# A change to a kernel

A Trainium2 kernel in raw Bass. Each change is traced through the code before it is run; then its result is given, and at the end why.

## The inputs

From the reference program:

~~~python
D_MODEL = 1024
BATCH = 1
SEQ = 256
DEPTH = 2
N_MEM = 256
RMS_EPS = 1e-6
MAX_POS_OFFSET = 1024
MASK_VALUE = -1e30
SSM_GROUPS = 32
SSM_GROUP_CH = 16
SSM_WIDTH = SSM_GROUPS * SSM_GROUP_CH
SSM_STATE = 64
MLA_HEADS = 8
MLA_Q_RANK = 512
MLA_KV_RANK = 256
MLA_NOPE = 64
MLA_ROPE = 32
MLA_V = 64
MLA_WIDTH = MLA_HEADS * MLA_V
ROPE_THETA = 10000.0
Q_BLOCK = 128
HG_HEADS = 4
HG_DK = 128
HG_DV = 128
HG_WIDTH = HG_HEADS * HG_DK
HG_CHUNK = 64
X_HEADS = 4
X_HEAD_DIM = 128
X_WIDTH = X_HEADS * X_HEAD_DIM
D_FF = -(-(8 * D_MODEL) // (3 * 256)) * 256
N_BRANCH = 3
IN_SPLITS = [SSM_WIDTH, MLA_Q_RANK, MLA_KV_RANK, MLA_ROPE,
             HG_HEADS * HG_DK, HG_HEADS * HG_DK, HG_HEADS * HG_DV, HG_HEADS * HG_DV,
             N_BRANCH * D_MODEL]
D_IN = sum(IN_SPLITS)
HEAD_DIM = 64
A_HEADS = 8
A_KV = 1
A_WINDOW = 128
A_QBLOCK = 128
B_HEADS = 8
B_KV = 2
CMP_LEN = 32
CMP_STRIDE = 16
CMP_HIDDEN = 256
SLC_LEN = 64
SLC_TOPN = 8
WIN_LEN = 512
B_QBLOCK = 128
C_HEADS = 16
def setup_inputs(seed=0):
    out = dict(first_inputs(seed))
    for name, value in second_inputs(seed + 1).items():
        if name != "x":
            out[name + "_2"] = value
    return out
def setup_inputs(seed=0):
    import zlib
    import numpy as np
    out = dict(_drawn_inputs(seed))
    spreads = {}
    factors = {'ssm_lam_re': 64.0,
     'ssm_lam_im': 3.712,
     'ssm_b_re': 5.275,
     'ssm_b_im': 5.169,
     'ssm_c_re': 5.256,
     'ssm_c_im': 5.194,
     'ssm_log_step': 3.943,
     'mla_q_norm': 8.0,
     'mla_kv_norm': 4.61,
     'norm_cross': 7.441,
     'norm_mem': 4.862,
     'b_ada_2': 8.0,
     'norm_g_2': 8.0,
     'a_sinks_2': 22.211,
     'cmp_pe_k_2': 8.0,
     'cmp_w1_k_2': 5.437,
     'cmp_w2_k_2': 5.116,
     'cmp_pe_v_2': 8.0,
     'final_g_2': 7.38}
    for name, (base, spread) in spreads.items():
        noise = np.random.default_rng([zlib.crc32(name.encode()), seed]).standard_normal(out[name].shape)
        drawn = base * np.exp(spread * noise) if base else spread * noise
        out[name] = __import__('jax').numpy.asarray(drawn.astype(out[name].dtype))
    for name, factor in factors.items():
        out[name] = (out[name] * factor).astype(out[name].dtype)
    return out
~~~

## The kernel

This version passes the check below. Parts that the changes do not touch are left out, as marked.

~~~python
from contextlib import ExitStack
import itertools
import math
import numpy as np
import concourse.bass as bass
from concourse import mybir
F32 = mybir.dt.float32
I32 = mybir.dt.int32
U8 = mybir.dt.uint8
ALU = mybir.AluOpType
ACT = mybir.ActivationFunctionType
AXX = mybir.AxisListType.X
P = 128
# ... lines 14 to 23 left out
SSM_W, QR, KVR, ROPE = 512, 512, 256, 32
# ... lines 25 to 48 left out
PROBS = LAG + 2
RING = 8
WORK_BANKS = 6
def shape_constants():
# ... lines 53 to 79 left out
    at, cols, n = {}, [], 0
    for name, a in parts.items():
        at[name] = (n, n + a.shape[1])
# ... lines 83 to 90 left out
_, CONST_AT, _ = shape_constants()
NCONST = max(b for _, b in CONST_AT.values())
ROWS = {}
for _name, _n in (("mix", 8), ("cross", 8), ("mem", 8), ("ffn", 8), ("qn", 4), ("kvn", 2), ("gn", 1),
                  ("d", 4), ("lre", 16), ("lim", 16), ("lb0", 4), ("lb1", 4), ("c", 8), ("b_ada", 24)):
    ROWS[_name] = (sum(n for _, n in ROWS.values()), _n)
# ... lines 97 to 99 left out
        self.at = {n: first + i for i, n in enumerate(names)}
# ... lines 101 to 121 left out
    def evacuated(self, eng, name):
        n = self.at[name]
        eng.wait_ge(self.free[n % len(self.free)], n // len(self.free) + 1)
    def release(self, ins, name):
        ins.then_inc(self.free[self.at[name] % len(self.free)], 1)
class Ring:
    def __init__(self, pieces, landed, done, ring):
        self.pieces, self.landed, self.done, self.ring = pieces, landed, done, ring
        self.at = {p[0]: i for i, p in enumerate(pieces)}
        assert len(self.at) == len(pieces)
    def start(self, eng, n):
        _, src, kt, cols, _, _ = self.pieces[n]
# ... lines 134 to 136 left out
        else:
            half = cols // 2
            eng.dma_start(dst[:, :, 0:half], src[0]).then_inc(self.landed[n % RING], 16)
            eng.dma_start(dst[:, :, half:cols], src[1]).then_inc(self.landed[n % RING], 16)
# ... lines 141 to 154 left out
    def arrived(self, eng, key):
# ... lines 156 to 158 left out
        _, _, kt, cols, _, _ = self.pieces[n]
# ... lines 160 to 171 left out
class Chain:
    def __init__(self, eng, step):
        self.eng, (self.sem, self.count) = eng, step
    def __call__(self, ins):
        ins.then_inc(self.sem, 1)
        self.count[0] += 1
        self.eng.wait_ge(self.sem, self.count[0])
class Attention:
    def __init__(self, units, jobs, ojobs, sems, probs, turned, stats, ident, base=0):
        self.u, self.jobs, self.ojobs = units, jobs, ojobs
        self.negmax_ready, self.rows_ready = sems
        self.probs, self.turned, self.stats, self.ident = probs, turned, stats, ident
        self.steps = len(units) + LAG + 1
# ... lines 185 to 188 left out
    def pe(self, nc, pe, i, between):
# ... lines 190 to 198 left out
        if 0 <= i - LAG < len(self.u):
            j = i - LAG
            u = self.u[j]
            b = self.jobs.begin(pe, f"{u['name']} turned")
# ... lines 203 to 209 left out
        if 0 <= i - LAG - 1 < len(self.u):
# ... lines 211 to 216 left out
            self.jobs.evacuated(pe, f"{u['name']} turned")
# ... lines 218 to 220 left out
            for s, v in enumerate(vs):
                n = v.shape[0]
                t0 = P if s and u["keys"][0] <= P else 0
                ins = nc.tensor.matmul(b[:, t0:S], v, self.turned[0:n, j % 2, s, t0:S],
# ... lines 225 to 227 left out
    def act(self, nc, act, i):
        if 0 <= i - LAG < len(self.u):
            j = i - LAG
            u = self.u[j]
            b = self.jobs.full(act, f"{u['name']} turned")
            n = min(P, u["keys"][0])
            ins = nc.scalar.activation(self.turned[0:n, j % 2, 0, :], b[0:n, 0:S], ACT.Copy)
            if u["keys"][1] > P:
                t0 = P if u["keys"][0] <= P else 0
                ins = nc.scalar.activation(self.turned[:, j % 2, 1, t0:S], b[:, S + t0:2 * S], ACT.Copy)
            self.jobs.release(ins, f"{u['name']} turned")
# ... lines 239 to 250 left out
    def dve(self, nc, dve, link, i):
        if i < len(self.u):
# ... lines 253 to 260 left out
            if u["keys"][0] == u["keys"][1]:
                n = u["keys"][0]
                ins = nc.vector.tensor_reduce(most, b.rearrange("p (t k) -> p t k", t=TT)[:, :, 0:n], AXX, ALU.max,
                                              negate=scaled)
            else:
                for t in range(TT):
                    ins = nc.vector.tensor_reduce(most[:, t:t + 1], b[:, t * S:t * S + u["keys"][t]], AXX, ALU.max,
# ... lines 268 to 275 left out
        if 0 <= i - 1 < len(self.u):
# ... lines 277 to 284 left out
            for t in range(TT):
                row = self.probs[:, (i - 1) % PROBS, t, 0:u["keys"][t]]
                if u.get("gate") is not None:
                    ins = nc.vector.tensor_scalar(row, row, inv[:, t:t + 1], u["gate"][:, t:t + 1], ALU.mult, ALU.mult)
                else:
                    ins = nc.vector.tensor_scalar(row, row, inv[:, t:t + 1], None, ALU.mult)
# ... lines 291 to 298 left out
class PairAttention:
    def __init__(self, units, jobs, ojobs, sems, psum, scratch, stats, ident, base=0):
        self.u, self.jobs, self.ojobs, self.psum = units, jobs, ojobs, psum
        self.negmax_ready, self.rows_ready = sems
        self.probs, self.turned = scratch
        self.stats, self.ident, self.base = stats, ident, base
        self.steps = len(units) + PAIR_LAG + 1
# ... lines 306 to 308 left out
    def row(self, i, h, t, n):
        at = 768 * (i % (PAIR_LAG + 1)) + (128 * h if t == 0 else 256 + 256 * h)
        return self.probs[:, at:at + n]
    def column(self, i, s):
        at = 768 * (i % 2) + 512 * s
        return self.turned[:, at:at + (256 if s else 512)].rearrange("p (h t) -> p h t", h=2)
# ... lines 315 to 328 left out
    def outputs(self, nc, pe, j):
# ... lines 330 to 334 left out
        for s in range(len(vs)):
            self.jobs.evacuated(pe, f"{u['name']} turned {s}")
        if "v_wait" in u:
            u["v_wait"](pe)
        for s, v in enumerate(vs):
# ... lines 340 to 345 left out
    def scores(self, nc, pe, which):
# ... lines 347 to 351 left out
        for at in range(last + 1):
            for group in [which] if at else [(i,) for i in which]:
                for t in range(TT):
                    for i, h in itertools.product(group, range(2)):
# ... lines 356 to 361 left out
    def turn(self, nc, pe, j):
        u = self.u[j]
        for s in range(-(-u["keys"][1] // P)):
            b = self.jobs.begin(pe, f"{u['name']} turned {s}")
# ... lines 366 to 368 left out
            for h in range(2):
                for t in range(TT):
                    if u["keys"][t] > s * P:
                        at = h * S + t * P if s == 0 else h * P
                        ins = nc.tensor.transpose(b[0:n, at:at + P],
                                                  self.row(j, h, t, u["keys"][t])[:, s * P:s * P + n], self.ident)
# ... lines 375 to 380 left out
    def copies(self, nc, act, j):
        u = self.u[j]
        for s in range(-(-u["keys"][1] // P)):
            b = self.jobs.full(act, f"{u['name']} turned {s}")
# ... lines 385 to 388 left out
            self.jobs.release(ins, f"{u['name']} turned {s}")
    def exponentials(self, nc, act, i):
# ... lines 391 to 393 left out
        for h in range(2):
# ... lines 395 to 397 left out
            for t in range(TT):
                n = u["keys"][t]
                ins = nc.scalar.activation(self.row(i, h, t, n), b[:, t * S:t * S + n], ACT.Exp,
# ... lines 401 to 403 left out
    def dve(self, nc, dve, link, i, before_store=None):
# ... lines 405 to 412 left out
    def maxima(self, nc, dve, link, i):
# ... lines 414 to 423 left out
        for view, heads in views:
            if u["keys"][0] == u["keys"][1]:
                n = u["keys"][0]
                ins = nc.vector.tensor_reduce(most[:, heads], view.rearrange("p h (t k) -> p h t k",
                                                                             t=TT)[:, :, :, 0:n],
                                              AXX, ALU.max, negate=True)
            else:
                for t in range(TT):
                    ins = nc.vector.tensor_reduce(most[:, heads, t], view[:, :, t * S:t * S + u["keys"][t]], AXX,
# ... lines 433 to 440 left out
    def rows_normed(self, nc, dve, link, i):
# ... lines 442 to 450 left out
        for h in range(2):
            for t in range(TT):
                row = self.row(i, h, t, u["keys"][t])
                if u.get("gate") is not None:
                    ins = nc.vector.tensor_scalar(row, row, inv[:, h, t:t + 1], u["gate"](h)[:, t:t + 1], ALU.mult,
                                                  ALU.mult)
                else:
                    ins = nc.vector.tensor_scalar(row, row, inv[:, h, t:t + 1], None, ALU.mult)
# ... lines 459 to 468 left out
def pair_jobs(units, fill=None):
    names = []
    for i in range(len(units) + PAIR_LAG + 1):
        if i < len(units):
            names += [f"{units[i]} scores {n}" for n in range(2)]
        if 0 <= i - PAIR_LAG < len(units):
            u = units[i - PAIR_LAG]
            names += [f"{u} turned {s}" for s in range(1 if u.endswith("cmp") else 2)]
        names += [x for x in (fill or {}).get(i, []) if not x.startswith(("tanh", "part"))]
    return names
def tensor_helpers(nc, pe, jobs, ojobs, ring, m):
# ... lines 480 to 489 left out
    def sum_squares_after(name, source, squares, before, summed, nth, outputs, between=None):
# ... lines 491 to 495 left out
        pe.wait_ge(summed, nth)
# ... lines 497 to 502 left out
    def transposed(name, pieces, c0, src, kt, widths=(P, P), ready=None, tile_ready=None,
# ... lines 504 to 509 left out
        for n, width in enumerate(widths):
# ... lines 511 to 519 left out
    def natural(name, pieces, src, kt, tiles, c0=0, width=512):
        b = jobs.begin(pe, name)
        w = [ring.arrived(pe, p) for p in pieces]
        for n, t in enumerate(tiles):
# ... lines 524 to 536 left out
    def ada(layer, n):
        b = jobs.begin(pe, f"ada{layer}{n}")
        w = [ring.arrived(pe, f"ada{layer}{n}.{h}") for h in range(2)]
# ... lines 540 to 544 left out
    def ada_turned(layer, n):
        b = ojobs.begin(pe, f"ada{layer}{n} turned")
        jobs.evacuated(pe, f"ada{layer}{n}")
        for i in range(4):
            ins = nc.tensor.transpose(b[:, i * P:(i + 1) * P], m["ada_rows"][(6 * layer + n) % ADA_SLOTS][:, i * P:(i + 1) * P],
                                      ident)
        ins.then_inc(ojobs.done, 1)
    return close, sum_squares, sum_squares_after, transposed, natural, sum_summed, ada, ada_turned
def ada_store(V, dve, link, m, ojobs, layer, n):
    name = f"ada{layer}{n} turned"
    b = ojobs.full(dve, name).rearrange("p (i s k) -> p i s k", i=4, s=4)
    ojobs.release(V.tensor_reduce(m["ada_sum"], b[:, :, :, 0], AXX, ALU.add), name)
    ojobs.evacuated(dve, name)
# ... lines 558 to 563 stand in the diff
    link(V.scalar_tensor_tensor(out=t, in0=r, scalar=-0.5 / n, in1=r, op0=ALU.mult, op1=ALU.mult))
    link(V.scalar_tensor_tensor(out=t, in0=total, scalar=n * EPS, in1=t, op0=ALU.add, op1=ALU.mult))
    return V.scalar_tensor_tensor(out=r, in0=t, scalar=1.5, in1=r, op0=ALU.add, op1=ALU.mult)
def add_squares(V, dve, link, squares, summed, pair, before):
# ... lines 568 to 576 left out
def attention_jobs(units, fill=None):
    names = []
    for i in range(len(units) + LAG + 1):
# ... lines 580 to 582 left out
        if 0 <= i - LAG < len(units):
            names.append(f"{units[i - LAG]} turned")
# ... lines 585 to 623 left out
ADA_SLOTS = 5
# ... lines 625 to 628 left out
def layer_plan(layer, before):
# ... lines 630 to 649 left out
    for _, turned, scored, fill in MLA_VISITS:
        names += [f"{MLA_UNITS[i]} turned {s}" for i in turned for s in range(2)]
# ... lines 652 to 657 left out
    names += [f"ada{l}{n}" for l, n in ADA_GAP[layer]]
# ... lines 659 to 661 left out
def layer_o_plan(layer):
    names = ["square latents", "hg out 0", "hg out 1", "ssm out 0", "ssm out 1"] + [f"mla heads{c}" for c in range(4)]
    names += ["square xc", "mem heads0", "mem heads1", "square xf"]
    return names + [f"ada{l}{n} turned" for l, n in ADA_GAP[layer]]
def layer_pieces(a, layer):
    out = []
    def piece(key, w, k0, kt, c0, cols, last, of=layer):
        source = [w[of, k0 * P:(k0 + kt) * P, c0:c0 + cols].rearrange("(k p) n -> p k n", p=P)]
        out.append((key, source, kt, cols, last, 1))
    def wide(key, w, c0, cols, last, of=layer):
        for h in range(2):
            piece(f"{key}.{h}", w, 4 * h, 4, c0, cols, last, of)
# ... lines 674 to 713 left out
    for l, n in ADA_GAP[layer]:
        wide(f"ada{l}{n}", a["w_ada_2"], 512 * n, 512, f"ada{l}{n}", l)
# ... lines 716 to 721 left out
def load_rows(eng, layer, a, m, rows_in):
    rows = m["rows"]
    def row(name, src):
        at, n = ROWS[name]
        eng.dma_start(rows[at:at + n, :], src).then_inc(rows_in, 16)
    vec = "(a p) -> a p"
    row("mix", a["norm_mix"][layer].rearrange(vec, p=P))
    row("cross", a["norm_cross"][layer].rearrange(vec, p=P))
    row("mem", a["norm_mem"][layer].rearrange(vec, p=P))
    row("ffn", a["norm_ffn"][layer].rearrange(vec, p=P))
    row("qn", a["mla_q_norm"][layer].rearrange(vec, p=P))
    row("kvn", a["mla_kv_norm"][layer].rearrange(vec, p=P))
    row("gn", a["hg_g_norm"][layer].rearrange(vec, p=P))
    row("d", a["ssm_d"][layer].rearrange("(i g) h -> i (g h)", g=8))
    row("lre", a["ssm_lam_re"][layer].rearrange("(j g) p -> j (g p)", g=2))
    row("lim", a["ssm_lam_im"][layer].rearrange("(j g) p -> j (g p)", g=2))
    row("lb0", a["hg_lb"][0].rearrange(vec, p=P))
    row("lb1", a["hg_lb"][1].rearrange(vec, p=P))
    row("c", a["c_2"][0].rearrange(vec, p=P))
    row("b_ada", a["b_ada_2"][layer].rearrange(vec, p=P))
# ... lines 742 to 747 left out
    param(braw[:, 0], a["ssm_b_re"][layer].rearrange("(j g) p h -> (g p) j h", g=2))
    param(braw[:, 1], a["ssm_b_im"][layer].rearrange("(j g) p h -> (g p) j h", g=2))
    param(craw[:, 0], a["ssm_c_re"][layer].rearrange("(i g) h p -> (g h) i p", g=8))
    param(craw[:, 1], a["ssm_c_im"][layer].rearrange("(i g) h p -> (g h) i p", g=8))
# ... lines 752 to 758 stand in the diff
    psum = m["psum"]
    jobs, ojobs, ring = books[layer]
    jobs_before = books[layer - 1][0] if layer else None
    const, ident, ones = m["const"], m["const"]("ident"), m["const"]("ones")
    xT, hT, memT, par, sm = m["xT"], m["hT"], m["memT"], m["par"][layer], m["small"]
# ... lines 764 to 786 left out
    X = [QKr[:, 2048 + 1024 * i:3072 + 1024 * i] for i in range(2)]
# ... lines 788 to 806 left out
    probs, turned = m["probs"], m["turned"]
# ... lines 808 to 810 left out
    def col(name, i=0, n=1):
        at, _ = ROWS[name]
        return par[:, at + i:at + i + n]
# ... lines 814 to 879 left out
        at = down_half(half, g)
# ... lines 881 to 890 left out
    for c in range(MLA_H // 2):
        def strip(h, width, c=c):
            at = width * ((2 * c + h) % (P // width))
            return slice(at, at + width)
        mla_units.append(dict(
            name=MLA_UNITS[c], keys=(P, S), wait=lambda pe: None, v_wait=lambda pe: jobs.evacuated(pe, "mv1"),
            parts=[(lambda h, t, c=c, strip=strip: qN[strip(h, NOPE), c, t * P:(t + 1) * P],
                    lambda h, n, c=c, strip=strip: kN[strip(h, NOPE), c, 0:n]),
                   (lambda h, t, c=c, strip=strip: qR[strip(h, ROPE), c // 2, t * P:(t + 1) * P],
                    lambda h, n, strip=strip: krope[strip(h, ROPE), 0:n])],
# ... lines 901 to 919 left out
    mem = Attention(mem_units, jobs, ojobs, att_sems, probs, turned, m["stats"], ident,
                    base=layer * UNITS + len(mla_units))
    @block.tensor
    def _(pe):
        (close, sum_squares, sum_squares_after, transposed, natural, sum_summed, ada,
         ada_turned) = tensor_helpers(nc, pe, jobs, ojobs, ring, m)
# ... lines 926 to 941 left out
        def turned_in(name, src, which, times=1):
            for c in which:
# ... lines 944 to 946 left out
                for _, i, t in itertools.product(range(times), range(2), range(TT)):
# ... lines 948 to 985 left out
        for n, part in enumerate(("re", "im")):
            b = jobs.begin(pe, f"bT {part}")
# ... lines 988 to 991 left out
        for n, part in enumerate(("re", "im")):
            b = jobs.begin(pe, f"cT {part}")
# ... lines 994 to 1005 left out
        def early_job(name):
# ... lines 1007 to 1009 left out
            for i, p in enumerate(PRODUCTS[job]):
# ... lines 1011 to 1045 left out
        def level_job(level):
# ... lines 1047 to 1050 left out
            for h in range(HG_H):
# ... lines 1052 to 1058 left out
                else:
                    for t, g in itertools.product(range(TT), range(2)):
# ... lines 1061 to 1108 left out
        def ssm_out(i):
# ... lines 1110 to 1112 left out
            for nth, (w, by, part) in enumerate(((0, 0, 0), (2, 1, 1), (1, 1, 0), (1, 0, 1))):
                for n in range(GROUP):
                    at = slice(32 * n, 32 * n + 32)
                    ins = nc.tensor.matmul(ssm_out.bank[at, (i % 2) * S:(i % 2) * S + S], cT[:, w, i, at],
                                           products[(2 * i + n // 2) % 3][by][:, n % 2, part, :],
# ... lines 1118 to 1204 left out
        for outputs, turned, scored, names in MLA_VISITS:
# ... lines 1206 to 1286 left out
        for part in ADA_GAP[layer]:
# ... lines 1288 to 1342 left out
    def _(act):
        link = Chain(act, act_step)
        def squares(residual=None):
# ... lines 1346 to 1384 left out
        nc.scalar.activation(step, par[:, NROWS:NROWS + NPAIR], ACT.Exp).then_inc(sig["step_ready"], 1)
# ... lines 1386 to 1519 left out
        for _, turned, scored, _ in MLA_VISITS:
# ... lines 1521 to 1590 left out
    def _(pool):
        pool.wait_ge(sig["rows_in"], 16 * NROWS_IN)
        if layer:
            jobs_before.full(pool, "params")
        nc.gpsimd.tensor_copy(srows.rearrange("j (g p) -> j g p", g=2),
                              m["steps_in"].unsqueeze(2).broadcast_to([NPAIR, 2, 64])).then_inc(sig["steps_spread"], 1)
        jobs.full(pool, "kx1 right" if layer else "mem3")
        nc.gpsimd.memset(lf[:, :, 0:1], 0.0)
        nc.gpsimd.memset(A0, 0.0)
        nc.gpsimd.memset(A1, 0.0).then_inc(sig["attn_cleared"], 1)
        nc.gpsimd.memset(Bm[0], 0.0)
        nc.gpsimd.memset(Bm[1], 0.0).then_inc(sig["b_cleared"], 1)
        pool.wait_ge(sig["raw_in"], 16 * NRAW_IN)
        if layer == 0:
            pool.wait_ge(sig["tables_in"], 16 * 3)
        for c, sign in enumerate((1.0, -1.0)):
            for g, half in enumerate(("even", "odd")):
                dst = Cm[c].rearrange("p (i g n) -> p i g n", i=4, g=2)[:, :, g, :]
                ins = nc.gpsimd.tensor_scalar(dst, craw[:, c], const(half), sign, ALU.mult, ALU.mult)
            ins.then_inc(sig["c_made"], 1)
        jobs.full(pool, "bT re")
        nc.gpsimd.memset(SCR[:, 2560:3072], 0.0).then_inc(sig["attn_cleared"], 1)
    @block.vector
    def _(dve):
        link = Chain(dve, dve_step)
        V = nc.vector
        def refine(name, nth, parts, book=jobs, scratch=m["newton"], signal="root"):
            b = book.full(dve, name)
            dve.wait_ge(sig[signal], nth)
# ... lines 1620 to 1639 left out
        def norm_memory(place, of, signal):
            at, _ = ROWS["mem"]
            for k in range(KT):
                ins = V.tensor_scalar(place(k), memT[:, k, :], m["par"][of][:, at + k:at + k + 1], None, ALU.mult)
# ... lines 1644 to 1685 left out
        link(V.scalar_tensor_tensor(out=turns, in0=lim, scalar=1.0 / TWO_PI, in1=step, op0=ALU.mult, op1=ALU.mult))
        link(V.tensor_scalar(mod, turns, ROUND, ROUND, ALU.add, ALU.subtract))
        link(V.tensor_tensor(turns, turns, mod, ALU.subtract))
        V.scalar_tensor_tensor(out=absturns, in0=turns, scalar=-1.0, in1=turns, op0=ALU.mult,
                               op1=ALU.max).then_inc(sig["angle_ready"], 1)
# ... lines 1691 to 2015 left out
        def mix_gate_tokens(which, to=gate_mixed):
# ... lines 2017 to 2062 left out
        for _, turned, scored, _ in MLA_VISITS:
# ... lines 2064 to 2136 left out
        def residual(prefix, before=None):
            for c in range(4):
                if c == 3 and before is not None:
                    add_squares(V, dve, link, sig["squares"], sig["summed"], lambda c: sq[:, 2 * c:2 * c + 2, :], before)
                x = xT[:, 2 * c:2 * c + 2, :].rearrange("p n t -> p (n t)")
                b = jobs.full(dve, f"{prefix}{c}")
                jobs.release(V.tensor_tensor(x, x, b, ALU.add), f"{prefix}{c}")
            jobs.evacuated(dve, f"{prefix}3")
# ... lines 2145 to 2197 left out
        for i in range(mem.steps):
# ... lines 2199 to 2228 left out
        def mix_tokens():
            t = [[hT[:, 4 * half:4 * half + 4, n * P:(n + 1) * P] for n in range(2)] for half in range(2)]
            dve.wait_ge(sig["normed"], 3 * KT)
            for i, (x, y) in enumerate(((t[0][1], t[0][0]), (t[1][1], mixed[0]), (t[1][1], t[0][1]),
# ... lines 2233 to 2244 left out
        residual("mem out", 8)
# ... lines 2246 to 2250 left out
        for u in range(FF_STEPS):
# ... lines 2252 to 2287 left out
            if u < 2:
                ada_store(V, dve, link, m, ojobs, *ADA_GAP[layer][u])
        mix_down_tokens(2, (1, 2, 3))
        for u in range(FF_STEPS, FF_STEPS + DOWN_STEPS):
# ... lines 2292 to 2315 left out
            if u == FF_STEPS + 1:
                if layer == 0:
                    params("next params", m["par"][1], next_sig["par_ready"])
# ... lines 2319 to 2333 left out
A_UNITS = [f"a{c}" for c in range(4)]
B_UNITS = [f"b{c} {branch}" for c in range(4) for branch in ("slc", "win", "cmp")]
AB_UNITS = A_UNITS + B_UNITS
C_UNITS = [f"c{c}" for c in range(8)]
# ... lines 2338 to 2345 stand in the diff
SEVENS = ["V0", "Z0", "V1", "Z1"]
RAW = {0: 0, 4: 4, 5: 5}
# ... lines 2348 to 2356 stand in the diff
ROWS2 = {}
for _name, _n in (("nfinal", 8), ("ng0", 8), ("ng1", 8), ("final", 8), ("pe_k", 16), ("pe_v", 16)):
    ROWS2[_name] = (sum(n for _, n in ROWS2.values()), _n)
NROWS2 = sum(n for _, n in ROWS2.values())
def second_plan():
    names = ["ada04", "square 0", "square 1", "ada05", "ada10", "qa0", "qa1", "ka"]
    names += ["kw", "va", "vw"] + pair_jobs(AB_UNITS, AB_FILL)
    names += [f"even out{c}" for c in range(4)]
# ... lines 2365 to 2368 left out
def second_pieces(a):
    out = []
    def piece(key, w, k0, kt, c0, cols, last, of=0):
        source = [w[of, k0 * P:(k0 + kt) * P, c0:c0 + cols].rearrange("(k p) n -> p k n", p=P)]
        out.append((key, source, kt, cols, last, 1))
    def wide(key, w, c0, cols, last, of=0):
        for h in range(2):
            piece(f"{key}.{h}", w, 4 * h, 4, c0, cols, last, of)
    def ada(layer, n):
        wide(f"ada{layer}{n}", a["w_ada_2"], 512 * n, 512, f"ada{layer}{n}", layer)
    for part in ADA_FIRST:
        ada(*part)
# ... lines 2381 to 2391 left out
    for n in (1, 2, 3):
        ada(1, n)
    for n in range(2):
        wide(f"even out{n}", a["w_out_even_2"], 512 * n, 512, f"even out{2 * n + 1}")
    for n in (4, 5):
        ada(1, n)
# ... lines 2398 to 2413 left out
def load_second_params(eng, a, m, param_in):
# ... lines 2415 to 2417 left out
    def row(name, src):
        at, n = ROWS2[name]
        param(rows[at:at + n, :], src)
    vec = "(a p) -> a p"
    row("nfinal", a["norm_final"].rearrange(vec, p=P))
    row("ng0", a["norm_g_2"][0].rearrange(vec, p=P))
    row("ng1", a["norm_g_2"][1].rearrange(vec, p=P))
    row("final", a["final_g_2"].rearrange(vec, p=P))
    row("pe_k", a["cmp_pe_k_2"][0].rearrange("(m l) d -> m (l d)", l=2))
    row("pe_v", a["cmp_pe_v_2"][0].rearrange("(m l) d -> m (l d)", l=2))
def second_block(nc, block, a, m, sems, books, out):
    shared = sems["shared"]
    dve_step, act_step = shared["dve_step"], shared["act_step"]
    negmax_ready, rows_ready = shared["negmax_ready"], shared["rows_ready"]
    halves_moved = shared["halves_moved"]
    sig = sems["named"][DEPTH]
    psum = m["psum"]
    jobs, ojobs, ring = books[DEPTH]
    const, ident, ones = m["const"], m["const"]("ident"), m["const"]("ones")
    xT, hT, par, rstd, rows, ada = m["xT"], m["hT"], m["par2"], m["rstd"], m["rows2"], m["ada"]
    G, QKr, SCR = m["G"], m["QK"], m["SCR"]
    probs, turned = m["probs"], m["turned"]
# ... lines 2440 to 2471 left out
    def col(name, i=0, n=1):
        at, _ = ROWS2[name]
        return par[:, at + i:at + i + n]
# ... lines 2475 to 2515 left out
    for c in range(4):
        g = c // 2
        for i, (k, v) in enumerate(((kS[:, g, :], [vS[:, s, g, :] for s in range(TT)]),
# ... lines 2519 to 2537 left out
    @block.sync
    def _(sp):
        parts = halves_moved["x"] + halves_moved["mem"]
        for n in (1, 3):
            jobs.evacuated(sp, f"final{n}")
            at = slice(256 * (n - 1), 256 * (n - 1) + 512)
# ... lines 2544 to 2549 stand in the diff
         ada_turned) = tensor_helpers(nc, pe, jobs, ojobs, ring, m)
        def pair(n):
            return (2 * P * (n % 2), 2 * P * (n % 2) + P)
        def wide(key):
            return [f"{key}.0", f"{key}.1"]
        ada(*ADA_FIRST[0])
        sum_summed("square 0", lambda k: hT[:, k, :], sig["squares"], sig["summed"])
        sum_summed("square 1", m["gained_square"], sig["gained"], sig["gained_summed"])
        ada(*ADA_FIRST[1])
        ada(*ADA_FIRST[2])
        for part in ADA_FIRST[0:2]:
            ada_turned(*part)
# ... lines 2562 to 2572 left out
        ada_turned(*ADA_FIRST[2])
# ... lines 2574 to 2582 left out
        def hidden_turned(n, x):
            b = jobs.begin(pe, f"hidden {x} turned")
# ... lines 2585 to 2589 left out
        def k_cmp():
            b = jobs.begin(pe, "k cmp")
            pe.wait_ge(sig["small_in"], 16 * 5)
            jobs.evacuated(pe, "hidden k turned")
# ... lines 2594 to 2597 left out
        def v_cmp():
            b = jobs.begin(pe, "v cmp")
            jobs.evacuated(pe, "hidden v turned")
# ... lines 2601 to 2606 left out
        def out_part(prefix, c, tiles, tile_done):
# ... lines 2608 to 2612 left out
            for n, c0 in enumerate(pair(c)):
# ... lines 2614 to 2627 left out
        def ab_fill(i):
            for name in AB_FILL.get(i, []):
                n = int(name[-1]) if name[-1].isdigit() else None
                if name.startswith("tanh"):
# ... lines 2632 to 2639 stand in the diff
                    transposed("kvc", wide("kvcs"), (0, P), hT, KT)
                elif name == "ks":
                    transposed("ks", wide("kvcs"), (2 * P,), hT, KT, (P,))
                elif name == "vs":
# ... lines 2644 to 2656 left out
        for i in range(att_ab.steps):
# ... lines 2658 to 2662 left out
        def last_output(prefix, name, before, nth, between=None):
            sum_squares_after(name, sq, sig["squares"], before, sig["summed"], nth, [
                lambda: transposed(f"{prefix} out3", wide(f"{prefix} out1"), pair(3), z, KT)], between)
        finish("even", 6, even_tile)
        last_output("even", "square 2", 4, 2, lambda: ada(1, 4))
        ada(1, 5)
        for n in (4, 5):
            ada_turned(1, n)
        def seven_job(name):
# ... lines 2672 to 2675 left out
            for i, p in enumerate(PRODUCTS[job]):
# ... lines 2677 to 2712 left out
        for i in range(att_c.steps):
            att_c.pe(nc, pe, i)
            for name in C_FILL.get(i, []):
                if name.startswith("part"):
# ... lines 2717 to 2742 left out
    @block.scalar
    def _(act):
        link = Chain(act, act_step)
# ... lines 2746 to 2764 left out
        def square(n):
            warm()
            for c, tiles in enumerate(EVEN_TILES if n == 2 else ODD_TILES):
                jobs.evacuated(act, f"{'even' if n == 2 else 'odd'} out{c}")
# ... lines 2769 to 2772 left out
        def ada_copy(layer, n, slot_before=None):
            if slot_before:
                ojobs.full(act, f"ada{slot_before} turned")
            copy(f"ada{layer}{n}", m["ada_rows"][(6 * layer + n) % ADA_SLOTS])
        def shifted(layer):
            for k in range(KT):
                act.wait_ge(sig["scaled"], KT * layer + k + 1)
                nc.scalar.activation(hT[:, k, :], hT[:, k, :], ACT.Identity,
                                     bias=ada[:, 24 * layer + k:24 * layer + k + 1]).then_inc(sig["normed"], 1)
# ... lines 2782 to 2819 left out
        def ab_fill(i):
            for name in AB_FILL.get(i, []):
                n = int(name[-1]) if name[-1].isdigit() else None
                if name.startswith("part"):
# ... lines 2824 to 2826 left out
                elif name.startswith("ada"):
# ... lines 2828 to 2852 left out
        for i in range(att_ab.steps):
# ... lines 2854 to 2877 left out
        for i in range(att_c.steps):
            att_c.act(nc, act, i)
            for name in C_FILL.get(i, []):
                if name.startswith("tanh"):
                    tanh(name[-1])
                elif not name.startswith("part"):
# ... lines 2884 to 2892 left out
    @block.vector
    def _(dve):
        link = Chain(dve, dve_step)
        V = nc.vector
        def gains(n):
            link(V.tensor_scalar(gs[:, 8 * n:8 * n + 8], ada[:, 24 * n + 8:24 * n + 16], 1.0, None, ALU.add))
# ... lines 2899 to 2918 left out
        def residual(prefix, layer, before, all_tiles, after=None):
            for c, tiles in enumerate(all_tiles):
                if c == 3:
                    add_squares(V, dve, link, sig["squares"], sig["summed"], lambda c: sq[:, 2 * c:2 * c + 2, :], before)
                b = jobs.full(dve, f"{prefix}{c}")
                for i, k in enumerate(range(tiles.start, tiles.stop)):
                    ins = V.scalar_tensor_tensor(out=xT[:, k, :], in0=b[:, i * S:(i + 1) * S],
                                                 scalar=ada[:, 24 * layer + 16 + k:24 * layer + 17 + k],
                                                 in1=xT[:, k, :], op0=ALU.mult, op1=ALU.add)
                jobs.release(ins, f"{prefix}{c}")
                if after:
                    after(c)
            jobs.evacuated(dve, f"{prefix}{len(all_tiles) - 1}")
# ... lines 2932 to 2992 left out
        for part in ADA_FIRST:
            ada_store(V, dve, link, m, ojobs, *part)
        rope("kw", raw[:, 2:3, :])
        both_halves(kW, raw[:, 2, :])
        for i in range(att_ab.steps):
# ... lines 2998 to 3008 left out
            if i in (3, 8):
                c = (3, 8).index(i)
                rope(f"qb{c}", qb[:, 2 * c:2 * c + 2, :])
                roped()
# ... lines 3013 to 3023 stand in the diff
        def mix_weights(u, which):
            if u == len(SEVENS):
                return
            key = SEVENS[u].lower()
            split = "p k (m g n) -> p k g m n" if key[0] == "v" else "p k (g m n) -> p k g m n"
            w = [ring.arrived(dve, f"{key}.{h}").rearrange(split, g=2, m=2) for h in range(2)]
            q = [[w[half][:, :, :, m_, :] for half in range(2)] for m_ in range(2)]
# ... lines 3031 to 3035 left out
        def mix_tokens():
            t = [[hT[:, 4 * half:4 * half + 4, n * P:(n + 1) * P] for n in range(2)] for half in range(2)]
            dve.wait_ge(sig["normed"], 2 * KT)
            for i, (x, y) in enumerate(((t[0][1], t[0][0]), (t[1][1], mixed[0]), (t[1][1], t[0][1]),
# ... lines 3040 to 3085 left out
        for n in (4, 5):
            ada_store(V, dve, link, m, ojobs, 1, n)
        for i in range(att_c.steps):
# ... lines 3089 to 3097 left out
            if i == 5:
                gated(z[:, 0, :], c_out[:, 0, :], "c heads0")
# ... lines 3100 to 3102 left out
        residual("odd out", 1, 8, ODD_TILES, final_gains)
# ... lines 3104 to 3112 left out
def load_weights(nc, block, a, m, sems, ring):
    first, second = sems["named"][0], sems["named"][DEPTH]
    half_const = CONST_AT["ones"][1]
    @block.sync
    def _(sp):
        def put(dst, src, signal):
            sp.dma_start(dst, src).then_inc(signal, 16)
        def input_in(name, dst):
            for half in range(2):
                at = slice(half * D // 2, (half + 1) * D // 2)
                put(dst[:, :, at], a[name][0, :, at].rearrange("(t p) n -> p t n", p=P),
                    sems["shared"]["halves_moved"][name][half])
        def masks_in():
            ring.landed_first(sp)
            put(m["const_tile"][:, half_const:], a["c_const"][:, half_const:], first["tables_in"])
        def tables_in():
            load_raw(sp, 0, a, m, first["raw_in"])
            put(m["vm"][:, :, :].rearrange("p t n -> p (t n)")[:, 0:HALF * len(LEVELS)], a["c_levels"],
                first["tables_in"])
            put(m["kv"][:, 0, :].bitcast(I32), a["positions"][0].partition_broadcast(P), first["tables_in"])
            load_second_params(sp, a, m, second["rows_in"])
        def next_layer():
            sp.wait_ge(first["hg_gated"], 1)
            load_rows(sp, 1, a, m, sems["named"][1]["rows_in"])
            load_raw(sp, 1, a, m, sems["named"][1]["raw_in"])
        def small_params():
            put(m["sinks"], a["a_sinks_2"][0].partition_broadcast(P), second["small_in"])
            for n, x in enumerate("kv"):
                for half in range(2):
                    put(m["w2"][n][:, :, 64 * half:64 * half + 64],
                        a[f"cmp_w2_{x}_2"][0].rearrange("(h p) n -> p h n", p=P), second["small_in"])
        put(m["const_tile"][:, 0:half_const], a["c_const"][:, 0:half_const], first["ident_in"])
        input_in("x", m["QK"][:, 0:2048].rearrange("p (t n) -> p t n", t=TT))
        load_rows(sp, 0, a, m, first["rows_in"])
        summed = {f"{layer} down{c}.{g}": (sems["named"][layer]["weights_mixed"],
                                                4 * (UNITS_AHEAD + FF_STEPS + c + 1))
                  for layer in range(DEPTH) for c in range(DOWN_STEPS) for g in range(3)}
        ring.load(sp, {"0 hq.0": masks_in, "0 kv.0": tables_in, "0 glu gate.0": next_layer, "2 qb.0": small_params},
                  FIRST_PIECES, summed)
def build(nc, a, out):
    with ExitStack() as ctx:
        def sb(name, shape, dt=F32):
            return ctx.enter_context(nc.sbuf_tensor(name, shape, dt))
        def sem(name):
            return ctx.enter_context(nc.semaphore(name))
        m = {}
        m["const_tile"] = sb("const", [P, NCONST])[:, :]
        m["levels"] = sb("levels", [P, HALF * len(LEVELS)], U8)[:, :]
        m["reset"] = sb("reset", [P, 4 * (CHUNK + 1)])[:, :]
        m["const"] = lambda name: m["const_tile"][:, CONST_AT[name][0]:CONST_AT[name][1]]
        m["ring"] = sb("ring", [P, RING, 2048])
        for name in ("xT", "hT", "memT"):
            m[name] = sb(name, [P, KT, S])[:, :, :]
        m["G"] = sb("G", [P, 6176])
        m["QK"] = sb("QK", [P, 4096])
        m["SCR"] = sb("SCR", [P, 5120])
        m["par"] = [sb(f"par{n}", [P, NROWS + NPAIR]) for n in range(DEPTH)]
        m["c_wide"] = sb("c_wide", [P, KT, 32])[:, :, :]
        m["ada"] = sb("ada", [P, 48])[:, :]
        m["rows"] = sb("rows", [P, P])
        m["rows2"] = sb("rows2", [NROWS2, P])
        m["par2"] = sb("par2", [P, NROWS2])
        m["flag"] = sb("flag", [P, 1])[:, :]
        m["srows"] = sb("srows", [NPAIR, P])[:, :]
# ... lines 3177 to 3182 stand in the diff
        m["rstd"] = sb("rstd", [P, 2 * S])[:, :]
        m["newton"] = m["SCR"][:, 4608:5120]
        m["warm"] = sb("warm", [P, 1])[:, :]
        m["stats"] = sb("stats", [P, 32])
        m["pair_scratch"] = (m["SCR"][:, 2560:2560 + 768 * (PAIR_LAG + 1)], m["SCR"][:, 512:2048])
        m["probs"] = m["SCR"][:, 2048:2048 + 512 * PROBS].rearrange("p (r t k) -> p r t k", r=PROBS, t=TT)
        m["turned"] = m["SCR"][:, 512:1536].rearrange("p (r s t) -> p r s t", r=2, s=TT)
        m["hg"] = sb("hg", [P, 1024])[:, :]
        for name in ("uT", "ql", "kx"):
            m[name] = sb(name, [P, 4, S])[:, :, :]
        m["kv"] = sb("kv", [P, 2, S])[:, :, :]
        m["krope"] = sb("krope", [P, S])[:, :]
        for name in ("vx", "vm"):
            m[name] = sb(name, [P, TT, 512])
        for name, parts in (("bT", 2), ("cT", 3)):
            m[name] = sb(name, [P, parts, 4, P])
        m["braw"] = sb("braw", [P, 2, NPAIR, 16])
        m["craw"] = sb("craw", [P, 2, 4, 64])
        m["rope_cos"] = sb("rope_cos", [P, S])
        m["rope_sin"] = sb("rope_sin", [P, S])
        m["psum"] = ctx.enter_context(nc.psum_tensor("psum", [P, 8, 512], F32))
        m["ada_rows"] = [m["cT"][:, i].rearrange("p a b -> p (a b)") for i in range(3)]
        m["ada_rows"] += [m["bT"][:, i].rearrange("p a b -> p (a b)") for i in range(2)]
# ... lines 3206 to 3212 left out
        m["gained_square"] = lambda k: gained_pair(k // 2)[:, k % 2, :]
        m["nfinal"] = lambda k: m["par2"][:, ROWS2["nfinal"][0] + k:ROWS2["nfinal"][0] + k + 1]
        psum = m["psum"]
        work_free = [sem(f"bank_free{n}") for n in range(WORK_BANKS)]
# ... lines 3217 to 3223 stand in the diff
        books, pieces, before, o_before = [], [], 0, 0
        for stage, (plan, o_plan) in enumerate(plans()):
            jobs = Jobs(plan, pe_done, work_free, lambda b: psum[:, b, :], before)
            ojobs = Jobs(o_plan, o_done, o_free, lambda b: psum[:, WORK_BANKS + b, :], o_before)
            before, o_before = jobs.end, ojobs.end
            for key, src, kt, cols, last, dmas in layer_pieces(a, stage) if stage < DEPTH else second_pieces(a):
                pieces.append((f"{stage} {key}", src, kt, cols, jobs.at[last], dmas))
            books.append([jobs, ojobs])
        ring = Ring(pieces, landed, pe_done, m["ring"])
        for stage, book in enumerate(books):
            book.append(Weights(ring, stage))
        with nc.Block() as block:
            load_weights(nc, block, a, m, sems, ring)
            for layer in range(DEPTH):
                first_block_layer(nc, block, layer, a, m, sems, books)
            second_block(nc, block, a, m, sems, books, out)
def plans():
    out, before = [], 0
    for layer in range(DEPTH):
        out.append((layer_plan(layer, before), layer_o_plan(layer)))
        before += len(out[-1][0])
    out.append((second_plan(), SECOND_O))
    return out
def PHASES():
    return [p for p, _ in plans()]
# ... lines 3249 to 3254 left out
def kernel(**inputs):
# ... lines 3256 to 3259 left out
    consts, _, levels = shape_constants()
# ... lines 3261 to 3268 left out
~~~

## The check

Each version is built for the chip and then run in the instruction-level simulator with its race detector on. The run must end, and the outputs must be finite and agree with the reference within bounds. A version can fail by a data race, a semaphore race, a deadlock, NaN or inf, wrong values, a read of memory that it has not written, or a refusal by the build. The simulator fills memory that was never written with NaN and refuses most reads of bytes that still belong to an earlier tile. The race detector takes semaphore waits and drains, with what follows from them, as order. Queue order serves between TensorE's matmuls and transposes, except in the row-tile case below; on another engine it does not order a compute instruction's write after an earlier compute instruction's read, whatever the distance. It also counts as data races, when nothing orders them, two engines on one PSUM bank and 32-partition quadrant, reads included; two matmuls from different row tiles of one tiling mode into one bank and quadrant; and two Pool instructions in which different Q7 cores both read or both write the same 16 partitions, the cores being counted from each operand's start partition. A wait on an engine's compute instruction covers its earlier compute instructions. Most reads of SBUF or PSUM bytes last written under another tensor's name are refused, padding included.

## Change 1, to the kernel above

~~~diff
--- before.py
+++ after.py
@@ -558,6 +558,13 @@
     at = ROWS["b_ada"][0] + 4 * n
     link(V.tensor_tensor(m["ada"][:, 24 * layer + 4 * n:24 * layer + 4 * n + 4], m["ada_sum"],
                          m["par"][layer][:, at:at + 4], ALU.add))
+def ada_moved_store(V, dve, link, m, moved, layer, n, nth):
+    dve.wait_ge(moved, 16 * 16 * (nth + 1))
+    cols = m["ada_cols"][:, 16 * nth:16 * nth + 16].rearrange("p (s i) -> p i s", s=4)
+    link(V.tensor_reduce(m["ada_sum"], cols, AXX, ALU.add))
+    at = ROWS["b_ada"][0] + 4 * n
+    link(V.tensor_tensor(m["ada"][:, 24 * layer + 4 * n:24 * layer + 4 * n + 4], m["ada_sum"],
+                         m["par"][layer][:, at:at + 4], ALU.add))
 def approximate_root(nc, dst, src, n, eps):
     return nc.scalar.activation(dst, src, ACT.Abs_reciprocal_sqrt, scale=1.0 / n, bias=eps)
 def refine_root(V, link, total, r, t, n):
@@ -752,7 +759,7 @@
 def first_block_layer(nc, block, layer, a, m, sems, books):
     shared = sems["shared"]
     o_done = shared["o_done"]
-    dve_step, act_step, pool_step = (shared[n] for n in ("dve_step", "act_step", "pool_step"))
+    dve_step, act_step = (shared[n] for n in ("dve_step", "act_step"))
     negmax_ready, rows_ready = shared["negmax_ready"], shared["rows_ready"]
     halves_moved = shared["halves_moved"]
     sig, next_sig = sems["named"][layer], sems["named"][layer + 1]
@@ -2338,8 +2345,7 @@
 AB_FILL = {0: ["kvc"], 1: ["ks"], 2: ["vs", "qb0"], 3: ["qb1", "hidden v", "hidden k"],
            4: ["zb0", "hidden v turned", "hidden k turned"], 5: ["zb1", "k cmp", "v cmp"], 6: ["zb2"],
            7: ["zb3", "tanh b"], 8: ["za0"], 9: ["za1"], 10: ["za2"], 11: ["ada11"], 12: ["za3", "tanh a"], 13: ["ada12"],
-           14: ["ada13"], 16: ["part 0", "part ada11"], 17: ["part 1"],
-           18: ["part 2", "part ada12", "part ada13"]}
+           14: ["ada13"], 16: ["part 0"], 17: ["part 1"], 18: ["part 2"]}
 C_FILL = {0: ["q1", "k1"], 1: ["Z0 a", "Z0 b"], 2: ["q2", "k2"], 3: ["Z0 c", "Z0 d", "tanh c"], 4: ["q3", "k3"],
           5: ["V1 a", "V1 b"], 6: ["V1 c", "V1 d", "Z1 a"], 7: ["Z1 b", "Z1 c", "Z1 d", "tanh d"],
           8: ["part 0", "part 1"], 9: ["part 2"]}
@@ -2348,9 +2354,10 @@
 ODD_FIRST = ["q0", "k0", "V0 a", "V0 b", "V0 c", "V0 d"]
 TURNS = ["qa0", "qa1", "ka", "kw", "kvc", "qb0", "qb1"] + [f"{x}{n}" for n in range(4) for x in "qk"]
 GATES = {"a": (0, ["za0", "za1", "za2", "za3"]), "b": (4, ["zb0", "zb1", "zb2", "zb3"]), "c": (0, "Z0"), "d": (4, "Z1")}
+ADA_MOVED = [1, 2, 3]
 ADA_FIRST = [(0, 4), (0, 5), (1, 0)]
 SECOND_O = [f"ada{l}{n} turned" for l, n in ADA_FIRST] + [f"a heads{c}" for c in range(4)]
-SECOND_O += ["b heads0", "b heads1", "b heads2", "b heads3", "ada11 turned", "ada12 turned", "ada13 turned", "square 2"]
+SECOND_O += ["b heads0", "b heads1", "b heads2", "b heads3", "square 2"]
 SECOND_O += [f"ada1{n} turned" for n in (4, 5)] + [f"c heads{c}" for c in range(8)] + ["square 3"]
 EVEN_TILES = [slice(2 * c, 2 * c + 2) for c in range(4)]
 ODD_TILES = EVEN_TILES[0:3] + [slice(6, 7), slice(7, 8)]
@@ -2544,6 +2551,15 @@
             sp.dma_start(out[0, P:2 * P, at], o_nat[:, 1, at]).then_inc(parts[n], 16)
         for n in range(4):
             sp.wait_ge(parts[n], 32)
+    @block.gpsimd
+    def _(pool):
+        for nth, n in enumerate(ADA_MOVED):
+            jobs.evacuated(pool, f"ada1{n}")
+            row = m["ada_rows"][(6 + n) % ADA_SLOTS]
+            for strip, i in itertools.product(range(4), range(4)):
+                at = 16 * nth + 4 * strip + i
+                pool.dma_start(m["ada_cols"][:, at:at + 1],
+                               row[32 * strip:32 * strip + 1, i * P:(i + 1) * P]).then_inc(sig["ada_moved"], 16)
     @block.tensor
     def _(pe):
         (close, sum_squares, sum_squares_after, transposed, natural, sum_summed, ada,
@@ -2632,8 +2648,6 @@
                     continue
                 if name.startswith("ada"):
                     ada(1, int(name[4]))
-                elif name.startswith("part ada"):
-                    ada_turned(1, int(name[9]))
                 elif name.startswith("part"):
                     out_part("even", n, range(6), even_tile)
                 elif name == "kvc":
@@ -3013,11 +3027,9 @@
             if i == 13:
                 twice_silu("a")
                 gated(z[:, 0:4, :], a_out, *(f"a heads{c}" for c in range(4)))
-            if i == 16:
-                ada_store(V, dve, link, m, ojobs, 1, 1)
             if i == 18:
-                ada_store(V, dve, link, m, ojobs, 1, 2)
-                ada_store(V, dve, link, m, ojobs, 1, 3)
+                for nth, n in enumerate(ADA_MOVED):
+                    ada_moved_store(V, dve, link, m, sig["ada_moved"], 1, n, nth)
                 gains(1)
         dve.wait_ge(sig["x_normed"], KT)
         residual("even out", 0, 4, EVEN_TILES)
@@ -3177,6 +3189,7 @@
         m["steps_in"] = sb("steps_in", [NPAIR, 2])[:, :]
         m["small"] = sb("small", [P, 16 * 23])
         m["ada_sum"] = m["small"][:, 288:292]
+        m["ada_cols"] = sb("ada_cols", [P, 48])
         m["eps"] = sb("eps", [P, 1])[:, :]
         m["halfpi"] = sb("halfpi", [P, 1])[:, :]
         m["round"] = sb("round", [P, 1])[:, :]
@@ -3217,7 +3230,7 @@
         o_free = [sem(f"out_bank_free{n}") for n in range(2)]
         landed = [sem(f"weights_landed{n}") for n in range(RING)]
         pe_done, o_done = sem("jobs_done"), sem("out_jobs_done")
-        steps = {f"{n}_step": (sem(f"{n}_step"), [0]) for n in ("dve", "act", "pool")}
+        steps = {f"{n}_step": (sem(f"{n}_step"), [0]) for n in ("dve", "act")}
         sems = {"shared": dict(steps, o_done=o_done, negmax_ready=sem("negmax_ready"), rows_ready=sem("rows_ready"),
                                halves_moved={x: [sem(f"{x}_{half}_moved") for half in range(2)] for x in ("x", "mem")}),
                 "named": [Signals(n, sem) for n in range(DEPTH + 1)]}
~~~

### Trace

1. The diff, hunk by hunk.
 - `ada_moved_store` is new. It waits on `moved`, reduces 16 columns of `ada_cols` into `ada_sum`, and adds the bias into `m["ada"]`.
 - `pool_step` leaves the unpacking in `first_block_layer`.
 - `AB_FILL` loses `part ada11`, `part ada12` and `part ada13`.
 - `ADA_MOVED = [1, 2, 3]` is added, and `SECOND_O` loses three `turned` jobs.
 - A Pool block issues 48 DMAs from `ada_rows` to `ada_cols`, all incrementing `sig["ada_moved"]`.
 - The PE branch for `part ada` goes.
 - DVE drops the store at i = 16 and does all three at i = 18.
 - `ada_cols` [P, 48] is allocated, and the semaphore `pool_step` goes.

2. Does the new reduction compute the old value? The old path transposed `row[:, i*P:(i+1)*P]` into `b`, so column i*128 + 32*s of partition p held row[32s, i*128 + p]. `b[:, :, :, 0]` was then summed over s. The new DMA for (strip, i) writes row[32*strip, i*128 + p] to column 16*nth + 4*strip + i. First trip: nth 0, strip 0, i 0 gives column 0. Middle trip: nth 1, strip 2, i 3 gives 16 + 8 + 3 = 27. Last trip: nth 2, strip 3, i 3 gives 32 + 12 + 3 = 47, inside 48. The view `"p (s i) -> p i s"` with s=4 has i contiguous within s, as written. The reduction over X gives [P, 4], the shape of `ada_sum`. Values agree.

3. Is the operand legal? The source is one SBUF partition of 128 floats and the destination is 128 partitions of one float. Both are fp32, so there is no cast. Each side takes its partitions from dim 0, as the Trainium skill's SBUF page requires. The slowest non-1 dim is 128 on both sides. The shapes [1, 128] and [128, 1] differ while the element counts agree. Whether the builder insists on equal shapes is not shown by a printed line, so some risk remains. DMA does not touch PSUM here: `ada_rows` are slices of `cT` and `bT`.

4. Which row slots are read, and may they be overwritten? (6 + n) % 5 gives 2, 3, 4 for n = 1, 2, 3. The later `ada14` and `ada15` use 10 % 5 = 0 and 11 % 5 = 1. The printed later writes therefore miss the three slots under DMA. Earlier users of slot 4 are `ada04`, guarded by `ojobs.full(act, f"ada{slot_before} turned")`, and that job remains in `SECOND_O`. The lines passing `slot_before` are left out.

5. Is the row written before the DMA starts? Pool runs `jobs.evacuated(pool, f"ada1{n}")`, which waits for `free[n % 6]` at n // 6 + 1. The body of `copy`, which should release the bank on the ScalarE copy that writes the row, is left out, though a bank release can only sensibly follow the copy. An increment on that instruction means the data is written. Nothing printed opposes this.

6. Do the removed jobs leave anything unbalanced? The PE `begin` and `ada_turned` calls, the DVE `ojobs.full`, `release` and `evacuated`, and the `SECOND_O` names all go together for n = 1, 2, 3. Output bank parity flips from `square 2` on, since three entries vanish, but banks come from `self.at`. `square 2` now needs the bank of `b heads2` rather than of `ada12 turned`. Its consumer precedes the residual in the DVE program. No cycle appears.

7. Can the DVE wait at i = 18 hang? PE runs `ada(1, 3)` in the fill of step 14, and Pool waits only for that evacuation. 16 DMAs of 16 per part reach 256, 512 and 768. DVE asks for 16*16*(nth+1), the same totals. The counts are reachable, so no deadlock.

8. Does each of those waits identify its DMAs? All 48 go to one semaphore:
 `row[32 * strip:32 * strip + 1, i * P:(i + 1) * P]).then_inc(sig["ada_moved"], 16)`.
 Between part nth = 0 and part nth = 1, Pool executes only `jobs.evacuated(pool, "ada12")`, a wait on ScalarE's copy. It never waits for `ada_moved`, and DVE sends nothing back. So DMAs 16 to 31 may be in flight while some of DMAs 0 to 15 are unfinished. The first DVE wait is `dve.wait_ge(moved, 256)`. Suppose fifteen DMAs of part 0 have landed (240) and one of part 1 has landed (16). The value is 256 and the wait passes, while the sixteenth transfer of part 0 is outstanding on an engine that lags. The second wait, 512, can likewise be filled by part 2.

9. Could being on the same Pool queue close this? The Trainium skill's DMA page denies it. Completion is not FIFO per issuing engine, and two DMAs in flight sharing one semaphore can satisfy a threshold before the earlier has landed; it asks for one semaphore per in-flight slot. SWDGE posts from all 16 engines, each finishing on its own. The rule that a wait on an engine's compute instruction covers its earlier compute instructions concerns the engine's instructions, not transfers after issue. Only the last wait, 768, is the full count, and it comes after parts 0 and 1 have already been read.

10. Does some other DVE wait order part 0 before the read? At i = 18 the loop goes straight from `wait_ge(moved, 256)` to `tensor_reduce(m["ada_sum"], cols, ...)` on columns 0 to 15. Nothing else increments for a finished DMA, so other waits of that engine cannot imply it. The passing code's printed DMA waits in this style take full totals, for example 16 * 5 on `small_in` for exactly five puts and 16 * 3 on `tables_in` for three. A partial total that later DMAs may already be raising is new. It is both an ambiguous wait and, as its consequence, an unordered read of `ada_cols`.

11. Remaining places. `link` orders `ada_sum` from each reduction to its add, and each add to the next reduction. `gains(1)` follows the linked stores. `pool_step` has no use in the printed Pool block, and the semaphore count is unchanged with `ada_moved` in its place. `Signals(n, sem)` takes no name list, which suggests creation on demand; its body is left out. `ada_cols` adds only 192 bytes per partition, and the total cannot be formed from the printed lines.

12. Weighing. The arithmetic, slots, plan and reachable counts hold. The fault is the intermediate threshold: 256 and 512 on a semaphore that up to 48 unordered transfers increment. It does not depend on the simulated timing, because a detector sees that different increments can meet the wait. The data race on columns 0 to 31 is its consequence, so the semaphore race ranks first. A refusal over the differing DMA shapes is possible but has no line behind it, and a pass would need same-queue DMAs to be taken as completing in order. The forecast is a semaphore race on `ada_moved`.

Verdict before the run: it fails with a semaphore race (chance of passing: 17 in 100).

### Result

The version failed with a semaphore race.

~~~text
SemaphoreRace: DVE (I-14693) waits for semaphore $239 ada_moved_2 >= 256, which can be met by Pool (I-12003) (incremented it to 16), Pool (I-12004) (incremented it to 32), Pool (I-12005) (incremented it to 48), Pool (I-12006) (incremented it to 64), Pool (I-12007) (incremented it to 80), Pool (I-12008) (incremented it to 96), Pool (I-12009) (incremented it to 112), Pool (I-12010) (incremented it to 128), Pool (I-12011) (incremented it to 144), Pool (I-12012) (incremented it to 160), Pool (I-12013) (incremented it to 176), Pool (I-12014) (incremented it to 192), Pool (I-12015) (incremented it to 208), Pool (I-12016) (incremented it to 224), Pool (I-12017) (incremented it to 240), Pool (I-12018) (incremented it to 256) and also by Pool (I-12037) (incremented it to 528), Pool (I-12038) (incremented it to 544), Pool (I-12039) (incremented it to 560), Pool (I-12040) (incremented it to 576), P
~~~

## Trying a fix

Step 8 found this: I-14693 is the DVE wait with `nth` 0, I-12003 to I-12018 are its sixteen DMAs, and I-12037 to I-12040 (528 to 576) belong to `nth` 2; there the message is cut. All three stores run together, so each can wait for 768.

~~~diff
--- before.py
+++ after.py
@@ -560,5 +560,5 @@
                          m["par"][layer][:, at:at + 4], ALU.add))
 def ada_moved_store(V, dve, link, m, moved, layer, n, nth):
-    dve.wait_ge(moved, 16 * 16 * (nth + 1))
+    dve.wait_ge(moved, 16 * 16 * len(ADA_MOVED))
     cols = m["ada_cols"][:, 16 * nth:16 * nth + 16].rearrange("p (s i) -> p i s", s=4)
     link(V.tensor_reduce(m["ada_sum"], cols, AXX, ALU.add))
~~~

Each store now waits for 3 * 256 = 768, the sum of all 48 increments, so no transfer is left that could stand in for another, and every column has landed before the first reduction. Pool waits for nothing that DVE does at i = 18, so the higher count is reachable. No semaphore or space is added. A second fault behind the first, in the row slots or the shifted output banks, is the remaining risk, and a small one. Chance of passing: 86 in 100.

The patched version passed the check.

The pass confirms that the full total ends the semaphore race and that nothing hidden behind it fails the check; the patched version was not run on a chip. The patch cures the fault and keeps the whole change. It gives up only the chance to reduce an earlier part while a later one is still in flight. No hunk was tested alone.

## Why change 1 failed

A count proves that a batch has landed only if no transfer beyond those it counts can supply any of it. The Trainium skill's DMA page gives the rule: where DMAs in flight share one semaphore, increments of a later one can fill the count before an earlier one has fully landed. Before the change each part was transposed by PE, and DVE waited for that job with `ojobs.full(dve, name)`, so no DMA count was involved. By that page a chip can be harmed: DVE may reduce stale `ada_cols`.

The trace in hindsight. Step 8 decided it. Its example takes the extra increment from part 1, while the printed text names part 2; step 8 covers part 2 for the 512 wait, and the same reasoning reaches the first wait.

The recount holds: columns 27 and 47, slots 2, 3, 4, 192 bytes, and `square 2` behind `b heads2`. The consequence in steps 10 and 12, the unordered read of columns 0 to 31, is absent from the patched version. That both versions were built settles step 3's shape doubt and step 11's `Signals` doubt. Step 4's `slot_before` and step 5's `copy` rested on left-out lines; the patched version keeps both and passes.

To carry over. When several batches of DMAs increment one semaphore and a consumer waits for a partial total, check whether the later batch is issued only after the earlier one's completion has been waited for. If it is not, the partial total does not prove that the earlier batch has landed: the wait has to count every batch that may be in flight with it, or each batch needs its own semaphore.
